# A change to a kernel

A Trainium2 kernel in Tile. Each change is traced through the code before it is run; then its result is given, and at the end why.

## The inputs

From the reference program:

~~~python
D_MODEL = 1024
BATCH = 1
SEQ = 256
DEPTH = 1
MIX_WIDTH = D_MODEL
MOBA_HEAD_DIM = 64
MOBA_WIDTH = MIX_WIDTH // 2
MOBA_HEADS = MOBA_WIDTH // MOBA_HEAD_DIM
MOBA_BLOCK = 256
MOBA_TOPK = 3
MOBA_Q_CHUNK = 64
GDN_HEAD_DIM = 128
GDN_WIDTH = MIX_WIDTH - MOBA_WIDTH
GDN_HEADS = GDN_WIDTH // GDN_HEAD_DIM
GDN_CONV = 4
GDN_CHUNK = 64
N_GROUPS = 4
EXPERTS_PER_GROUP = 8
EXPERT_TOPK = 2
EXPERT_FF = D_MODEL // 4
RMS_EPS = 1e-6
IN_SPLITS = (MOBA_WIDTH, MOBA_WIDTH, MOBA_WIDTH, 3 * GDN_WIDTH, GDN_WIDTH, GDN_HEADS, GDN_HEADS)
IN_PROJ_WIDTH = 3 * MOBA_WIDTH + 4 * GDN_WIDTH + 2 * GDN_HEADS
GRID_W = 64
CTX_LEN = 256
HEAD_DIM = 64
A_HEADS = 8
A_KV_HEADS = 2
A_WINDOW = 128
A_BLOCK = 128
B_HEADS = 8
NA_MAX_KH = 8
NA_KW = 16
NA_ROW_BLOCK = 2
A_WIDTH = A_HEADS * HEAD_DIM
A_KV_WIDTH = A_KV_HEADS * HEAD_DIM
B_WIDTH = B_HEADS * HEAD_DIM
MIX_WIDTH_2 = A_WIDTH + B_WIDTH
IN_COLS = A_WIDTH + 2 * A_KV_WIDTH + 3 * B_WIDTH
N_MOD = 6
ROPE_BASE = 10000.0
EPS = 1e-6
def setup_inputs(seed=0):
    out = dict(first_inputs(seed))
    for name, value in second_inputs(seed + 1).items():
        if name != "x":
            out[name + "_2"] = value
    return out
def setup_inputs(seed=0):
    import zlib
    import numpy as np
    out = dict(_drawn_inputs(seed))
    spreads = {}
    factors = {'gdn_norm': 3.549,
     'final_norm': 2.919,
     'b_mod_2': 3.455,
     'norm1_g_2': 6.725,
     'qn_a_2': 8.0,
     'kn_a_2': 8.0,
     'sink_a_2': 8.0,
     'qn_b_2': 8.0,
     'kn_b_2': 8.0,
     'rpb_b_2': 25.646,
     'on_a_2': 13.955,
     'on_b_2': 19.901,
     'norm2_g_2': 3.933}
    for name, (base, spread) in spreads.items():
        noise = np.random.default_rng([zlib.crc32(name.encode()), seed]).standard_normal(out[name].shape)
        drawn = base * np.exp(spread * noise) if base else spread * noise
        out[name] = __import__('jax').numpy.asarray(drawn.astype(out[name].dtype))
    for name, factor in factors.items():
        out[name] = (out[name] * factor).astype(out[name].dtype)
    return out
~~~

## The kernel

This version passes the check below. Parts that the changes do not touch are left out, as marked.

~~~python
from contextlib import ExitStack
import numpy as np
import concourse.bass as bass
import concourse.tile as tile
from concourse import mybir
from concourse._compat import with_exitstack
F32 = mybir.dt.float32
F32R = mybir.dt.float32r
BF16 = mybir.dt.bfloat16
AF = mybir.ActivationFunctionType
ALU = mybir.AluOpType
AX = mybir.AxisListType
PSUM = bass.MemoryType.PSUM
P = 128
D = 1024
EPS = 1e-6
NEG = -1.0e30
C_ID, C_TRI = 0, 128
C_IO = 256
C_DN = C_IO + 32
C_SP = C_DN + 8
C_BM = C_SP + 1
C_SL = C_BM + 4
C_ROPE = C_SL + 2
C_CM = C_ROPE + 256
C_J = C_CM + 64
C_W = C_J + P
def constants():
# ... lines 29 to 40 left out
    for tt in range(2):
        t = tt * P + i
        for half, pos in ((0, t // 64), (1, t % 64)):
# ... lines 44 to 53 left out
    for n in range(7):
        b = 1 << n
        same = (i[:, None] // (2 * b)) == (i[None, :] // (2 * b))
        m = same & ((i[:, None] // b) % 2 == 1) & ((i[None, :] // b) % 2 == 0)
        l[:, n] = m if n else m.T
    e = i[:32, None, None] == 4 * np.arange(8)[None, :, None] + (i // 32)[None, None, :]
    return {"cst": c, "lvl": l.reshape(P, -1), "cst2": e.reshape(32, -1).astype(np.float32)}
@with_exitstack
def tile_kernel(ctx: ExitStack, tc: tile.TileContext, I, out, dbg=None):
    nc = tc.nc
    PE, ACT, DVE, POOL, SP = nc.tensor, nc.scalar, nc.vector, nc.gpsimd, nc.sync
    const = ctx.enter_context(tc.tile_pool(name="const", bufs=1))
    ring = ctx.enter_context(tc.tile_pool(name="ring", bufs=NRING))
    pers = ctx.enter_context(tc.tile_pool(name="pers", bufs=1))
    pso = ctx.enter_context(tc.tile_pool(name="pso", bufs=1, space=PSUM))
    S_ = {}
    def open_stage(name, psum):
        st = ExitStack()
        S_["act"] = st.enter_context(tc.tile_pool(name="act_" + name, bufs=1, reuse_waits="tile"))
        if psum:
            S_["ps"] = st.enter_context(tc.tile_pool(name="ps_" + name, bufs=1, space=PSUM, reuse_waits="tile"))
        S_["banks"] = psum
        S_["tmp"] = S_["act"]
        S_["junk"] = {"a": ("g2", G2), "c": ("jk", 2), "d": ("prb2", 3)}[name]
        return st
    def at(shape, tag, name, bufs=1, dt=F32):
        return S_["act"].tile(shape, dt, tag=tag, name=name, bufs=bufs)
    def open_part(name, psum):
        st = ExitStack()
        S_["tmp"] = st.enter_context(tc.tile_pool(name="tmp_" + name, bufs=1, reuse_waits="tile"))
        S_["ps"] = st.enter_context(tc.tile_pool(name="ps_" + name, bufs=1, space=PSUM, reuse_waits="tile"))
        S_["banks"] = psum
        return st
    def tmp_(shape, tag, name, bufs=1, dt=F32):
        return S_["tmp"].tile(shape, dt, tag=tag, name=name, bufs=bufs)
    def pt_(shape, tag, name):
        return S_["ps"].tile(shape, F32, tag=tag, name=name, bufs=S_["banks"][tag])
    def psm(shape, name, tag="sm"):
        return pso.tile(shape, F32, tag=tag, name=name)
    def dump(name, ap):
        if dbg and name in dbg:
            SP.dma_start(dbg[name], ap)
    nblk = [0]
    def load_block(src, name, extra=0):
        nblk[0] += 1
        if extra and nblk[0] % (NRING + extra) < extra:
            t = at([P, 2048], "rx", name, bufs=extra)
        else:
            t = ring.tile([P, 2048], F32, tag="blk", name=name)
        v = t.rearrange("p (a b) -> p a b", a=src.shape[1])
        SP.dma_start(v, src)
        return v
    def cols(w, c0, n=256):
        return w[:, c0:c0 + n].rearrange("(p k) c -> p k c", k=8)
    def rows(w, r0):
        return w[r0:r0 + 256].rearrange("(k p) c -> p k c", p=P)
    def split_w(v, name):
        hi = at(list(v.shape), "whi", name + "h", bufs=2, dt=F32R)
        lo = at(list(v.shape), "wlo", name + "l", bufs=2, dt=F32R)
        ACT.activation(hi, v, AF.Copy)
        DVE.tensor_tensor(lo, v, hi, op=ALU.subtract)
        return hi, lo
    def mm3(ps, lh, ll, rh, rl, start, stop):
        PE.matmul(ps, lhsT=lh, rhs=rh, start=start, stop=False)
        PE.matmul(ps, lhsT=lh, rhs=rl, start=False, stop=False)
        PE.matmul(ps, lhsT=ll, rhs=rh, start=False, stop=stop)
    def bc(ap, n):
        return ap[..., None].to_broadcast(list(ap.shape) + [n])
    def bcast_dma(dst, src, n):
        POOL.dma_start(dst, bass.AP(tensor=src.tensor, offset=src.offset, ap=[[0, P], [1, n]]))
    def rstd_of(ssq, n, mean, eps, name):
        v = tmp_([P, n], "rv", name + "v", bufs=4)
        DVE.tensor_scalar(v, ssq, mean, eps, op0=ALU.mult, op1=ALU.add)
        r = tmp_([P, n], "rs", name, bufs=4)
        S_["pow"] = POOL.tensor_tensor(r, v, mhalf[:, :n], op=ALU.pow)
        return r
    def row_rstd(src, name):
        ssq = tmp_([P, 2], "ssq", name + "q", bufs=2)
        tag, n_ = S_["junk"]
        j0 = tmp_([P, D], tag, "jk0", bufs=n_, dt=BF16)
        j1 = tmp_([P, D], tag, "jk1", bufs=n_, dt=BF16)
        ACT.activation(j0, src[:, 0], AF.Square, accum_out=ssq[:, 0:1])
        DVE.scalar_tensor_tensor(j1, src[:, 1], 1.0, src[:, 1], op0=ALU.mult, op1=ALU.mult, accum_out=ssq[:, 1:2])
        return rstd_of(ssq, 2, 1.0 / D, EPS, name)
    def diags(r, name):
        dg = tmp_([P, 2, P], "dg", name, bufs=2)
        for tt in range(2):
            DVE.tensor_scalar(dg[:, tt], ident, r[:, tt:tt + 1], None, op0=ALU.mult)
        return dg
    def scaled_T(src, dg, tag):
        for kp in range(4):
            pt = pt_([P, 2, 256], tag, "pt")
            for kk in range(2):
                for tt in range(2):
                    PE.matmul(pt[:, kk, tt * P:(tt + 1) * P], lhsT=src[:, tt, 2 * kp + kk::8], rhs=dg[:, tt] if dg is not None else ident,
                              start=True, stop=True)
            for kk in range(2):
                yield 2 * kp + kk, pt[:, kk]
    stage = open_stage("a", {"pj": 2, "rec": 3, "tr": 1})
    cst = const.tile([P, C_W], F32)
    ident = cst[:, C_ID:C_ID + P]
    tri = cst[:, C_TRI:C_TRI + P]
    cols_ = const.tile([P, 4, 8], F32)
    gA, gF, gN1, gN2 = (cols_[:, i] for i in range(4))
    lvl = at([P, 7, P], "lvl", "lvl", dt=BF16)
    x = pers.tile([P, 2, D], F32, tag="x", name="x")
    xv = I["x"][0].rearrange("(a p) d -> p a d", p=P)
    for tt in range(2):
        SP.dma_start(x[:, tt], xv[:, tt])
    SP.dma_start(cst, I["cst"])
    SP.dma_start(gA, I["attn_norm"][0].rearrange("(p k) -> p k", k=8))
    ones1 = const.tile([P, 1], F32)
    DVE.memset(ones1, 1.0)
    mhalf = const.tile([P, 16], F32)
    DVE.memset(mhalf, -0.5)
    identb = const.tile([P, P], BF16)
    maskn = const.tile([P, P], BF16)
    maskc = const.tile([P, P], BF16)
    DVE.tensor_copy(identb, ident)
    DVE.tensor_scalar(maskn, tri, -NEG, NEG, op0=ALU.mult, op1=ALU.add)
    r0 = row_rstd(x, "r0")
    early = S_["pow"].ins
    dg = diags(r0, "dg0")
    hth = at([P, 8, 256], "hth", "hth", dt=F32R)
    htl = at([P, 8, 256], "htl", "htl", dt=F32R)
    for k, p in scaled_T(x, dg, "rec"):
        ACT.activation(hth[:, k], p, AF.Copy, scale=gA[:, k:k + 1])
        DVE.scalar_tensor_tensor(htl[:, k], p, gA[:, k:k + 1], hth[:, k], op0=ALU.mult, op1=ALU.subtract)
    w_in = I["w_in"][0]
    with tc.issue_after(early):
        cw48 = at([48, P], "cw48", "cw48")
        POOL.dma_start(cw48, I["conv_w"][0].rearrange("i (c p) -> (i c) p", p=P))
        wgab = at([P, 8, 8], "wgab", "wgab")
        POOL.dma_start(wgab, cols(w_in, 3584, 8))
        agd = const.tile([P, 8], F32)
        bcast_dma(agd[:, 0:4], I["A_log"], 4)
# ... lines 190 to 193 left out
        c2t = pers.tile([P, 2, 8], F32, tag="c2t", name="c2t")
        POOL.dma_start(c2t[:, 0], I["c_2"][0].rearrange("(p k) -> p k", k=8))
        POOL.dma_start(c2t[:, 1], I["c_ctx_2"].rearrange("(p k) -> p k", k=8))
        bmc = pers.tile([P, 6, 8], F32, tag="bmc", name="bmc")
        POOL.dma_start(bmc, I["b_mod_2"][0].rearrange("(s p k) -> p s k", s=6, k=8))
        for i, nm in enumerate(("ffn_norm", "norm1_g_2", "norm2_g_2")):
            POOL.dma_start(cols_[:, 1 + i], I[nm][0].rearrange("(p k) -> p k", k=8))
    pc = pt_([P, 48], "tr", "pc")
    PE.transpose(pc, cw48, cst[:48, C_ID:C_ID + 48])
    cw = const.tile([P, 4, 12], F32)
    DVE.tensor_copy(cw.rearrange("p a b -> p (a b)"), pc)
    sc2t = pers.tile([P, 2, 8], F32, tag="sc2t", name="sc2t")
    ACT.activation(sc2t, c2t, AF.Exp, scale=-1.0)
    DVE.tensor_scalar(sc2t, sc2t, 1.0, None, op0=ALU.add)
    DVE.reciprocal(sc2t, sc2t)
    DVE.tensor_tensor(sc2t, sc2t, c2t, op=ALU.mult)
    sil = pers.tile([P, 8, 2, 16], F32, tag="sil", name="sil")
# ... lines 211 to 214 left out
    mod = pers.tile([P, 6, 8, 2], F32, tag="mod", name="mod")
    w_mod = I["w_mod_2"][0]
    def mod_steps():
        for n in range(6):
            part = at([P, D], "part", "part")
            for half in range(2):
                p = psm([P, 512], "pmod", "mo")
                wm = w_mod[:, n * D + half * 512:n * D + half * 512 + 512].rearrange("(p k) c -> p k c", k=8)
                for kk in range(2):
                    w = load_block(wm[:, 4 * kk:4 * kk + 4], "wmod")
                    for j in range(4):
                        PE.matmul(p[32 * j:32 * j + 32], lhsT=sil[:, 4 * kk + j].rearrange("p a b -> p (a b)"), rhs=w[:, j],
                                  start=kk == 0, stop=kk == 1)
                    if kk == 0:
                        yield
                ACT.activation(part[:, half * 512:half * 512 + 512], p, AF.Copy)
                if half == 0:
                    yield
            p = psm([P, 8, 2], "pcol", "mo")
            for k in range(8):
                PE.matmul(p[:, k], lhsT=part[:, k::8], rhs=cst[:, C_SL:C_SL + 2], start=True, stop=True)
            DVE.tensor_tensor(mod[:, n], p, bc(bmc[:, n], 2), op=ALU.add)
            if n in (1, 4):
                DVE.scalar_tensor_tensor(mod[:, n], mod[:, n], 1.0, bc((gN1, gN2)[n // 4], 2), op0=ALU.add, op1=ALU.mult)
            yield
    MODA = [0, 0, 1, 1, 2, 2, 2, 2, 2, 2, 2, 2, 2, 2]
    mods = mod_steps()
    def more_mod(n=1):
        for _ in range(n):
            next(mods, None)
    gT = {}
    def proj_T(c0, name):
        hi, lo = split_w(load_block(cols(w_in, c0), name), name)
        for c in range(2):
            pp_ = pt_([P, 256], "pj", name + "p")
            cs = slice(c * P, (c + 1) * P)
            for k in range(8):
                mm3(pp_, hi[:, k, cs], lo[:, k, cs], hth[:, k], htl[:, k], k == 0, k == 7)
            yield c, pp_
        more_mod(MODA.pop(0))
    pss = psm([P, 2, 8], "pss")
    def gdn_proj(kind, base):
        for half in range(2):
            for c, pp_ in proj_T(1536 + (base + 2 * half) * P, f"w{kind}{half}"):
# ... lines 259 to 266 left out
                if c == 0:
                    gpair = at([P, 2, 256], "gv" if kind == "v" else "g2", f"g{kind}{half}", bufs=2 if kind == "v" else G2)
                o = gpair[:, c]
                DVE.scalar_tensor_tensor(o, th, 1.0, a, op0=ALU.add, op1=ALU.mult)
# ... lines 271 to 283 left out
    DVE.tensor_tensor(wgl, wgab, wgh, op=ALU.subtract)
# ... lines 285 to 290 left out
    for tt in range(2):
        PE.transpose(pg[:, tt], g8[:, tt * P:(tt + 1) * P], cst[:8, C_ID:C_ID + 8])
    expA = const.tile([P, 4], F32)
# ... lines 294 to 300 left out
    DVE.tensor_scalar(s, z, 2.0, None, op0=ALU.add)
    DVE.reciprocal(s, s)
    DVE.tensor_tensor(s, s, z, op=ALU.mult)
    DVE.tensor_tensor(s2, s, s, op=ALU.mult)
# ... lines 305 to 307 left out
    DVE.scalar_tensor_tensor(pp, pp, 1.0, s, op0=ALU.add, op1=ALU.mult)
    DVE.tensor_scalar(y, y, 0.0, None, op0=ALU.max)
    DVE.scalar_tensor_tensor(gg, pp, 2.0, y, op0=ALU.mult, op1=ALU.add)
    DVE.scalar_tensor_tensor(gg, gg, -1.0, expA[:, None, :].to_broadcast([P, 2, 4]), op0=ALU.mult, op1=ALU.mult)
    DVE.tensor_scalar(bt, bt, 1.0, None, op0=ALU.add)
# ... lines 313 to 336 left out
    BT, QT = {}, {}
    for h in range(4):
        pr = pt_([P, 256], "rec", "pr")
        for tt in range(2):
# ... lines 341 to 353 left out
    TW = {}
    for blk in range(2):
        bi = 2 * blk
        W = at([P, 4, P], "g2", f"W{blk}", bufs=G2)
        T = at([P, 4, P], "g2", f"T{blk}", bufs=G2)
# ... lines 359 to 366 left out
    for n in range(1, 7):
        for blk in range(2):
            T, W = TW[blk]
# ... lines 370 to 372 left out
            U = at([P, 4, P], "g2", "U", bufs=G2)
# ... lines 374 to 384 left out
    for tt in range(2):
# ... lines 386 to 390 left out
    py = pt_([P, 4, P], "rec", "py")
# ... lines 392 to 397 left out
    DVE.tensor_tensor(vt[1], vt[1], pb, op=ALU.subtract)
    py = pt_([P, 4, P], "rec", "py")
# ... lines 400 to 404 left out
    for tt in range(2):
# ... lines 406 to 419 left out
    DVE.tensor_tensor(c2, cc, cc, op=ALU.mult)
    DVE.tensor_tensor(c2, c2, oss, op=ALU.mult)
    ro = rstd_of(c2.rearrange("p a b -> p (a b)"), 8, 1.0 / P, EPS, "ro").rearrange("p (a b) -> p a b", a=2)
    DVE.scalar_tensor_tensor(cc, cc, 0.5, ro, op0=ALU.mult, op1=ALU.mult)
    def proj_tok(c0, name):
        hi, lo = split_w(load_block(cols(w_in, c0), name), name)
        p = pt_([P, 2, 256], "pj", name + "p")
        for tt in range(2):
            ts = slice(tt * P, (tt + 1) * P)
            for k in range(8):
                mm3(p[:, tt], hth[:, k, ts], htl[:, k, ts], hi[:, k], lo[:, k], k == 0, k == 7)
        more_mod(MODA.pop(0))
        return p
    zg = at([P, 2, 512], "e4", "zg", bufs=3)
    for half in range(2):
# ... lines 435 to 444 left out
        for half in range(2):
# ... lines 446 to 448 left out
    for half in range(2):
# ... lines 450 to 453 left out
    for tt in range(2):
# ... lines 455 to 457 left out
    for hp in range(2):
        pt = pt_([P, 2, 2, P], "tr", "pto")
        for hh in range(2):
            for tt in range(2):
# ... lines 462 to 465 left out
        DVE.tensor_tensor(mixl[:, ks], pv, mixh[:, ks], op=ALU.subtract)
    pm = pt_([P, P], "tr", "pm")
    PE.transpose(pm, tri, ident)
    DVE.tensor_scalar(maskc, pm, -NEG, NEG, op0=ALU.mult, op1=ALU.add)
    mst = at([P, 4, 3, 2, 2], "mst", "mst")
    for m in range(4):
        prs = []
        st = mst[:, m]
        for s_ in range(2):
            rs = slice(64 * s_, 64 * s_ + 64)
            sc = pt_([P, 3, P], "rec", "sc")
            PE.matmul(sc[:, 0], lhsT=mqT[rs, m, 0:P], rhs=mkT[rs, m, 0:P], start=True, stop=False)
            PE.matmul(sc[:, 0], lhsT=identb, rhs=maskc, start=False, stop=True)
            s12 = sc[:, 1:3].rearrange("p a b -> p (a b)")
            PE.matmul(s12, lhsT=mqT[rs, m, P:256], rhs=mkT[rs, m], start=True, stop=False)
            PE.matmul(sc[:, 2], lhsT=identb, rhs=maskc, start=False, stop=True)
            pr_ = at([P, 3, P], "g2", "prb", bufs=G2)
            for qt, (a, b) in enumerate(((0, 1), (1, 3))):
# ... lines 484 to 490 left out
        for s_ in range(2):
            rs = slice(64 * s_, 64 * s_ + 64)
            dgm = at([P, 2, P], "dg", "dgm", bufs=2)
            for qt in range(2):
                DVE.tensor_scalar(dgm[:, qt], ident, st[:, 2, s_, qt:qt + 1], None, op0=ALU.mult)
            pt = pt_([P, 3, P], ("tr", "rec")[s_], "ptp")
            for j in range(3):
                PE.matmul(pt[:, j], lhsT=prs[s_][:, j], rhs=dgm[:, min(j, 1)], start=True, stop=True)
            pT = at([P, 3, P], "g2", "pTs", bufs=G2)
            (DVE.tensor_copy if s_ else ACT.copy)(pT, pt)
            vs = slice((2 * m + s_) * 64, (2 * m + s_) * 64 + 64)
            PE.matmul(pe_[rs], lhsT=mv[:, 0, vs], rhs=pT[:, 0:2].rearrange("p a b -> p (a b)"), start=True, stop=False)
            PE.matmul(pe_[rs, P:256], lhsT=mv[:, 1, vs], rhs=pT[:, 2], start=False, stop=True)
        ACT.activation(mixh[:, m], pe_, AF.Copy)
        DVE.tensor_tensor(mixl[:, m], pe_, mixh[:, m], op=ALU.subtract)
    po2 = [pt_([P, 512], ("pj", "pj", "rec", "rec")[i], f"po{i}") for i in range(4)]
    for n_, kb in enumerate((2, 3, 0, 1)):
        hi, lo = split_w(load_block(rows(I["w_out"][0], kb * 256), f"wo{kb}"), f"wo{kb}")
        for kk in range(2):
            k = 2 * kb + kk
            for tt in range(2):
                for nh in range(2):
                    ns = slice(nh * 512, nh * 512 + 512)
                    ts = slice(tt * P, (tt + 1) * P)
                    mm3(po2[2 * tt + nh], mixh[:, k, ts], mixl[:, k, ts], hi[:, kk, ns], lo[:, kk, ns],
                        n_ == 0 and kk == 0, n_ == 3 and kk == 1)
    for tt in range(2):
        for nh in range(2):
# ... lines 519 to 524 left out
    stage = open_stage("c", None)
    part = open_part("c1", {"gu": 2, "y": 2, "tr": 1})
    wr = tmp_([P, 8, 36], "wr", "wr")
    ACT.dma_start(wr[:, :, 0:4], I["w_group"][0].rearrange("(p k) c -> p k c", k=8))
# ... lines 529 to 532 left out
    DVE.tensor_tensor(trisb, tri, ident, op=ALU.subtract)
# ... lines 534 to 536 left out
    pl = psm([P, 2, 36], "pl")
    for k, p in scaled_T(x, None, "gu"):
        if k % 2:
            DVE.tensor_scalar(hT[:, k], p, gF[:, k:k + 1], None, op0=ALU.mult)
        else:
            ACT.activation(hT[:, k], p, AF.Copy, scale=gF[:, k:k + 1])
    r1 = row_rstd(x, "r1")
    pl36 = psm([36, 256], "pl36")
    for k in range(8):
        PE.matmul(pl36, lhsT=wr[:, k], rhs=hT[:, k], start=k == 0, stop=k == 7)
# ... lines 547 to 549 left out
    for tt in range(2):
        PE.transpose(pl[:, tt], l36[:, tt * P:(tt + 1) * P], cst[:36, C_ID:C_ID + 36])
    ctr = [0]
    def sm(shape, name, dt=F32):
        ctr[0] += 1
        return tmp_(shape, f"{name}{ctr[0]}", name, dt=dt)
    L = sm([P, 2, 36], "L")
    for tt in range(2):
# ... lines 558 to 561 left out
    def first_max(v, n, dn, name):
        m = sm([P, 2], name + "m")
        DVE.tensor_reduce(m, v, axis=AX.X, op=ALU.max)
        e = sm([P, 2, n], name + "e")
        DVE.tensor_tensor(e, v, bc(m, n), op=ALU.is_equal)
        DVE.tensor_tensor(e, e, dn, op=ALU.mult)
        f = sm([P, 2], name + "f")
        DVE.tensor_reduce(f, e, axis=AX.X, op=ALU.max)
        o = sm([P, 2, n], name + "o")
        DVE.tensor_tensor(o, dn, bc(f, n), op=ALU.is_equal)
        return m, o
    gm, ohg = first_max(gl, 4, dn4, "g")
    ge = sm([P, 2, 4], "ge")
    DVE.tensor_tensor(ge, gl, bc(gm, 4), op=ALU.subtract)
    ACT.activation(ge, ge, AF.Exp)
    ig4 = sm([P, 2, 4, 8], "ig4")
    DVE.tensor_tensor(ig4, el, bc(ohg, 8), op=ALU.mult)
# ... lines 579 to 582 left out
    DVE.scalar_tensor_tensor(ig2, oh1, NEG, ig, op0=ALU.mult, op1=ALU.add)
    m2_, oh2 = first_max(ig2, 8, dn8, "t2")
    sel8 = sm([P, 2, 8], "sel8")
    DVE.tensor_tensor(sel8, oh1, oh2, op=ALU.add)
    sel = sm([P, 2, 4, 8], "sel")
    selb = sm([P, 2, 32], "selb", BF16)
    for tt in range(2):
        DVE.tensor_tensor(sel[:, tt], bc(ohg[:, tt], 8), sel8[:, tt][:, None, :].to_broadcast([P, 4, 8]), op=ALU.mult)
    sel = sel.rearrange("p a g e -> p a (g e)")
    DVE.tensor_copy(selb, sel)
    prk = psm([P, 2, 32], "prk")
    PE.matmul(prk[:, 0], lhsT=trisb, rhs=selb[:, 0], start=True, stop=True)
    PE.matmul(prk[:, 1], lhsT=onesb, rhs=selb[:, 0], start=True, stop=False)
    PE.matmul(prk[:, 1], lhsT=trisb, rhs=selb[:, 1], start=False, stop=True)
    rrp = at([P, 2, 32], "rrp", "rrp")
    DVE.scalar_tensor_tensor(rrp, prk, 1.0, sel, op0=ALU.add, op1=ALU.mult)
    pgr = sm([P, 2], "pgr")
    DVE.tensor_reduce(pgr, ge, axis=AX.X, op=ALU.add)
    e2 = sm([P, 2], "e2")
    DVE.tensor_tensor(e2, m2_, m1_, op=ALU.subtract)
    ACT.activation(e2, e2, AF.Exp)
    den = sm([P, 2], "den")
    DVE.scalar_tensor_tensor(den, e2, 1.0, pgr, op0=ALU.add, op1=ALU.mult)
    DVE.reciprocal(den, den)
    wth = sm([P, 2, 8], "wth")
    DVE.tensor_tensor(wth, oh2, bc(e2, 8), op=ALU.mult)
    DVE.tensor_tensor(wth, wth, oh1, op=ALU.add)
    DVE.tensor_tensor(wth, wth, bc(den, 8), op=ALU.mult)
    comb = at([P, 2, 4, 8], "comb", "comb")
    for tt in range(2):
        DVE.tensor_tensor(comb[:, tt], bc(ohg[:, tt], 8), wth[:, tt][:, None, :].to_broadcast([P, 4, 8]), op=ALU.mult)
    comb = comb.rearrange("p a g e -> p a (g e)")
    ovm = sm([P, 2, 32], "ovm")
    DVE.tensor_scalar(ovm, rrp, 32.5, None, op0=ALU.is_gt)
    ovc = sm([P, 2, 32], "ovc")
    DVE.tensor_tensor(ovc, ovm, comb, op=ALU.mult)
    ovn = sm([P, 1], "ovn")
    DVE.tensor_reduce(ovn, ovm, axis=AX.XY, op=ALU.add)
    pov = psm([1, 1], "pov")
    PE.matmul(pov, lhsT=ovn, rhs=ones1, start=True, stop=True)
    ovi = sm([1, 1], "ovi", mybir.dt.int32)
    DVE.tensor_copy(ovi, pov)
    def wexp(w, e, k, name):
        return load_block(w[e // 8, e % 8].rearrange("(p k) c -> p k c", k=k), name, RX)
    wg_, wu_, wd_ = I["w_gate"][0], I["w_up"][0], I["w_down"][0]
    hs = tmp_([P, 2, D], "e8", "hs")
    hhi = at([P, 2, D], "hhi", "hhi", dt=F32R)
    hlo = at([P, 2, D], "hlo", "hlo", dt=F32R)
    S = at([P, 2, 32, 32], "S", "S", dt=F32R)
    io = cst[:, C_IO:C_IO + 32]
    for g in range(4):
        for tt in range(2):
            DVE.tensor_tensor(S[:, tt, 8 * g:8 * g + 8], io[:, None, :].to_broadcast([P, 8, 32]),
                              bc(rrp[:, tt, 8 * g:8 * g + 8], 32), op=ALU.is_equal)
    with tc.high_priority(offset=HP):
        for tt in range(2):
            DVE.tensor_scalar(hs[:, tt], x[:, tt], r1[:, tt:tt + 1], None, op0=ALU.mult)
            ACT.activation(hhi[:, tt], hs[:, tt], AF.Copy)
            DVE.tensor_tensor(hlo[:, tt], hs[:, tt], hhi[:, tt], op=ALU.subtract)
    S = S.rearrange("p a e s -> p a (e s)")
    kvw = {}
    first = [wexp(wg_, j, 8, "eg") for j in range(4)] + [wexp(wu_, j, 8, "eu") for j in range(4)] + [wexp(wd_, j, 2, "ed") for j in range(4)]
    nov = nc.values_load(ovi, min_val=0, max_val=512)
    with tc.If(nov > 0):
        with tc.For_i(0, 32, 1) as e:
            def wov(w, k):
                src = w.rearrange("g e (p k) c -> (g e) p k c", k=k)[bass.ds(e, 1)].rearrange("e p k c -> (e p) k c")
                v = tmp_([P, 2048], "ov", "ov", bufs=3).rearrange("p (a b) -> p a b", a=k)
                SP.dma_start(v, src)
                return v
            oc = tmp_([P, 2, 1], "oc", "oc")
            DVE.tensor_tensor(oc, ovc[:, :, bass.ds(e, 1)], r1[:, :, None], op=ALU.mult)
            wv = [wov(wg_, 8), wov(wu_, 8)]
            hids = []
            for tt in range(2):
                ts = slice(tt * P, (tt + 1) * P)
                pgu = pt_([P, 2, 256], "gu", "pgu")
                for half in range(2):
                    for k in range(8):
                        PE.matmul(pgu[:, half], lhsT=hT[:, k, ts], rhs=wv[half][:, k], start=k == 0, stop=k == 7)
                sg = tmp_([P, 256], "sg", "sg", bufs=2)
                ACT.activation(sg, pgu[:, 0], AF.Silu, scale=r1[:, tt:tt + 1])
                DVE.scalar_tensor_tensor(sg, sg, oc[:, tt], pgu[:, 1], op0=ALU.mult, op1=ALU.mult)
                pt = pt_([P, 2, P], "tr", "pth")
                for k2 in range(2):
                    PE.transpose(pt[:, k2], sg[:, k2::2], ident)
                hid = tmp_([P, 2, P], "hid", "hid", bufs=2)
                ACT.activation(hid, pt, AF.Copy)
                hids.append(hid)
            wd = wov(wd_, 2)
            for tt in range(2):
                for nh in range(2):
# ... lines 675 to 679 left out
    part.close()
    part = open_part("c2", {"gu": 2, "y": 2, "tr": 1, "cx": 1})
    def gather(g):
        xg = tmp_([P, 8, 256], "xg", f"xg{g}", bufs=2)
        for kp in range(4):
            p = pt_([P, 2, 256], "y", "pgat")
            for kk in range(2):
                k = 2 * kp + kk
                n = 0
                for tt in range(2):
                    for hx in (hhi, hlo):
                        PE.matmul(p[:, kk], lhsT=hx[:, tt, k::8], rhs=S[:, tt, g * 256:g * 256 + 256],
                                  start=n == 0, stop=n == 3)
                        n += 1
            for kk in range(2):
                k = 2 * kp + kk
                if kk:
                    DVE.tensor_scalar(xg[:, k], p[:, kk], gF[:, k:k + 1], None, op0=ALU.mult)
                else:
                    ACT.activation(xg[:, k], p[:, kk], AF.Copy, scale=gF[:, k:k + 1])
        return xg
    xg = gather(0)
    combh = at([P, 2, 32], "combh", "combh", dt=F32R)
    combl = at([P, 2, 32], "combl", "combl", dt=F32R)
    DVE.tensor_copy(combh, comb)
    DVE.tensor_tensor(combl, comb, combh, op=ALU.subtract)
    pcw = psm([P, 8, 4], "pcw")
    for u in range(8):
        n = 0
        for tt in range(2):
            for cx in (combh, combl):
                PE.matmul(pcw[:, u], lhsT=S[:, tt, u * P:(u + 1) * P], rhs=cx[:, tt, 4 * u:4 * u + 4],
                          start=n == 0, stop=n == 3)
                n += 1
# ... lines 714 to 716 left out
    DVE.tensor_reduce(cwt, cwm, axis=AX.X, op=ALU.add)
    prt = psm([32, 256], "prt")
    for tt in range(2):
# ... lines 720 to 722 left out
    ST = at([P, 8, 256], "ST", "ST", dt=F32R)
    for u in range(8):
        p = psm([P, 256], "pst")
        PE.matmul(p, lhsT=esel[:, u * P:(u + 1) * P], rhs=rrT, start=True, stop=True)
        DVE.tensor_scalar(ST[:, u], p, cst[:, C_SP:C_SP + 1], None, op0=ALU.is_equal)
    gq64 = pers.tile([P, 4, 64], F32, tag="gq64", name="gq64")
    for i, nm in enumerate(("qn_a_2", "kn_a_2", "qn_b_2", "kn_b_2")):
        bcast_dma(gq64[:, i], I[nm], 64)
    gcol = pers.tile([P, 4], F32, tag="gcol", name="gcol")
# ... lines 732 to 737 left out
    def head_norm(p, nh, dst, name):
        src = p.rearrange("p t (n d) -> p t n d", d=64)
        sq = tmp_([P, 2, nh, 64], "hsq", "hsq", bufs=2)
        ACT.activation(sq, src, AF.Square)
        ss = tmp_([P, 2, nh], "hss", "hss", bufs=4)
        DVE.tensor_reduce(ss, sq, axis=AX.X, op=ALU.add)
        r = rstd_of(ss.rearrange("p a b -> p (a b)"), 2 * nh, 1.0 / 64, EPS, name).rearrange("p (a b) -> p a b", a=2)
        DVE.tensor_tensor(dst, src, bc(r, 64), op=ALU.mult)
    rope = cst[:, C_ROPE:C_ROPE + 256].rearrange("p (t s c) -> p t s c", t=2, s=2)
    def do_rope(src, nh, i, dst):
        t2 = tmp_([P, 2, nh, 64], "hsq", "rt2", bufs=2)
        cosg, sing = rgt[:, i, :, 0], rgt[:, i, :, 1]
        for h in range(2):
            for b in range(2):
                o, i_ = 32 * h + 16 * b, 32 * h + 16 * (1 - b)
                DVE.tensor_tensor(t2[:, :, :, o:o + 16], src[:, :, :, i_:i_ + 16],
                                  sing[:, :, None, o:o + 16].to_broadcast([P, 2, nh, 16]), op=ALU.mult)
        DVE.tensor_tensor(dst, src, cosg[:, :, None, :].to_broadcast([P, 2, nh, 64]), op=ALU.mult)
        DVE.tensor_tensor(dst, dst, t2, op=ALU.add)
    def kv_a(p, s, tag):
        DVE.tensor_copy(va[s], p[:, :, P:256])
        kn_ = tmp_([P, 2, 2, 64], "qn_", "kn_", bufs=2)
        head_norm(p[:, :, 0:P], 2, kn_, "rka")
        if s == 0:
            kr = tmp_([P, 2, 2, 64], "qn_", "kr", bufs=2)
            do_rope(kn_, 2, 1, kr)
            kn_ = kr
        kd = tmp_([P, 2, 2, 2, 64], "kd", "kd")
        for tt in range(2):
            DVE.tensor_copy(kd[:, tt], kn_[:, tt][:, :, None, :].to_broadcast([P, 2, 2, 64]))
        pt = pt_([P, 2, 256], tag, "pka")
        for kvh in range(2):
            for tt in range(2):
                PE.transpose(pt[:, kvh, tt * P:(tt + 1) * P], kd[:, tt, kvh].rearrange("p a b -> p (a b)"), ident)
        if s == 0:
            ACT.activation(kTa[s], pt, AF.Copy)
        else:
            ACT.activation(kTa[s], pt, AF.Copy, scale=gcol[:, 1:2])
    def qk_heads(p, half, dst, gi, tag, rope_=False):
        n_ = tmp_([P, 2, 4, 64], "qn_", "qn_", bufs=2)
        head_norm(p, 4, n_, "rq")
        if rope_:
            n2 = tmp_([P, 2, 4, 64], "qn_", "qr_", bufs=2)
            do_rope(n_, 4, 0, n2)
            n_ = n2
        pt = pt_([P, 2, 256], tag, "pqk")
        for tt in range(2):
            for m in range(2):
                PE.transpose(pt[:, m, tt * P:(tt + 1) * P], n_[:, tt, 2 * m:2 * m + 2].rearrange("p a b -> p (a b)"), ident)
        if rope_:
            ACT.activation(dst[:, 2 * half:2 * half + 2], pt, AF.Copy)
        else:
            ACT.activation(dst[:, 2 * half:2 * half + 2], pt, AF.Copy, scale=gcol[:, gi:gi + 1])
    kTa, kTb, va, vb = [None] * 2, [None] * 2, [None] * 2, [None] * 2
    def kv_tiles(s, make):
        kTa[s] = make([P, 2, 256], f"kTa{s}")
        kTb[s] = make([P, 4, 256], f"kTb{s}")
        va[s] = make([P, 2, P], f"va{s}")
        vb[s] = make([P, 2, 512], f"vb{s}")
    kvc = ctx.enter_context(tc.tile_pool(name="kvc", bufs=1, side="right", reuse_waits="tile"))
    kv_tiles(1, lambda shape, nm: kvc.tile(shape, F32, tag=nm, name=nm))
    w_in2 = I["w_in_2"][0]
    for u in range(8):
        if u % 2 == 0 and u:
            xg = gather(u // 2)
        gw = first[:4] if u == 0 else [wexp(wg_, 4 * u + j, 8, "eg") for j in range(4)]
        uw = first[4:8] if u == 0 else [wexp(wu_, 4 * u + j, 8, "eu") for j in range(4)]
        dw = first[8:] if u == 0 else [wexp(wd_, 4 * u + j, 2, "ed") for j in range(4)]
        if u == 7:
            for c0 in (512, 1280, 1536, 1792, 2048):
                kvw[c0] = load_block(cols(w_in2, c0), f"kv{c0}")
        pgu = pt_([P, 2, 256], "gu", "pgu")
        o = (u % 2) * P
        for half, ww in ((0, gw), (1, uw)):
            for k in range(8):
                for j in range(4):
                    PE.matmul(pgu[32 * j:32 * j + 32, half], lhsT=xg[:, k, o + 32 * j:o + 32 * j + 32], rhs=ww[j][:, k],
                              start=k == 0, stop=k == 7)
        sg = tmp_([P, 256], "sg", "sg", bufs=2)
        ACT.activation(sg, pgu[:, 0], AF.Silu)
        DVE.scalar_tensor_tensor(sg, sg, cwt[:, u:u + 1], pgu[:, 1], op0=ALU.mult, op1=ALU.mult)
        pt = pt_([P, 2, P], "tr", "pth")
        for k2 in range(2):
            PE.transpose(pt[:, k2], sg[:, k2::2], ident)
        hid = tmp_([P, 2, P], "hid", "hid", bufs=2)
        ACT.activation(hid, pt, AF.Copy)
        yh = tmp_([P, 2, 512], "yh", "yh", dt=F32R)
        yl = tmp_([P, 2, 512], "yl", "yl", dt=F32R)
        for nh in range(2):
            py = pt_([P, 512], "y", "pyd")
            for k2 in range(2):
                for j in range(4):
                    PE.matmul(py[32 * j:32 * j + 32], lhsT=hid[:, k2, 32 * j:32 * j + 32],
                              rhs=dw[j][:, k2, nh * 512:nh * 512 + 512], start=k2 == 0, stop=k2 == 1)
            ACT.activation(yh[:, nh], py, AF.Copy)
            DVE.tensor_tensor(yl[:, nh], py, yh[:, nh], op=ALU.subtract)
            for tt in range(2):
                p = psm([P, 512], "psc", ("sm", "mo")[tt])
                PE.matmul(p, lhsT=ST[:, u, tt * P:(tt + 1) * P], rhs=yh[:, nh], start=True, stop=False)
                PE.matmul(p, lhsT=ST[:, u, tt * P:(tt + 1) * P], rhs=yl[:, nh], start=False, stop=True)
                ns = slice(nh * 512, nh * 512 + 512)
                DVE.tensor_tensor(x[:, tt, ns], x[:, tt, ns], p, op=ALU.add)
        if u == 6:
            cx = tmp_([P, 2, D], "xg", "cx", bufs=2)
            for tt in range(2):
                SP.dma_start(cx[:, tt], I["ctx_2"][0][tt * P:(tt + 1) * P])
            dg = diags(row_rstd(cx, "rc"), "dgc")
            hcT = at([P, 8, 256], "hhi", "hcT")
            for k, p in scaled_T(cx, dg, "cx"):
                DVE.tensor_scalar(hcT[:, k], p, mod[:, 1, k, 1:2], mod[:, 0, k, 1:2], op0=ALU.mult, op1=ALU.add)
    def proj_ctx(c0, name):
        p = pt_([P, 2, 256], "cx", name + "p")
        for tt in range(2):
            for k in range(8):
                PE.matmul(p[:, tt], lhsT=hcT[:, k, tt * P:(tt + 1) * P], rhs=kvw[c0][:, k], start=k == 0, stop=k == 7)
        return p
    kv_a(proj_ctx(512, "cka"), 1, "tr")
    for half in range(2):
        qk_heads(proj_ctx(1280 + 256 * half, "ckb"), half, kTb[1], 3, "tr")
    for half in range(2):
        DVE.tensor_copy(vb[1][:, :, half * 256:half * 256 + 256], proj_ctx(1792 + 256 * half, "cvb"))
    part.close()
    stage.close()
    stage = open_stage("d", {"big": 4, "tr": 2})
    fB = at([P, D], "g1B", "fB")
    bcast_dma(fB, I["final_norm"], D)
    r2 = row_rstd(x, "r2")
    for tt in range(2):
        DVE.scalar_tensor_tensor(x[:, tt], x[:, tt], r2[:, tt:tt + 1], fB, op0=ALU.mult, op1=ALU.mult)
    dump("X", x)
    rgt = at([P, 2, 2, 2, 64], "rg", "rg")
    for i in range(2):
        for tt in range(2):
            DVE.tensor_tensor(rgt[:, i, tt, 0], rope[:, tt, 0], gq64[:, i], op=ALU.mult)
            rs_ = rope[:, tt, 1].rearrange("p (h b c) -> p h b c", h=2, b=2)
            ro_ = rgt[:, i, tt, 1].rearrange("p (h b c) -> p h b c", h=2, b=2)
            gsw = gq64[:, i].rearrange("p (h b c) -> p h b c", h=2, b=2)
            for b in range(2):
                DVE.tensor_tensor(ro_[:, :, b], rs_[:, :, b], gsw[:, :, 1 - b], op=ALU.mult)
    sinkB = at([P, 8], "sinkB", "sinkB")
    bcast_dma(sinkB, I["sink_a_2"], 8)
    nsink = at([P, 8], "nsink", "nsink")
    DVE.tensor_scalar(nsink, sinkB, -1.0, None, op0=ALU.mult)
    on8 = at([8, P], "on8", "on8")
    ACT.dma_start(on8[0:4], I["on_a_2"][0].rearrange("(m p) -> m p", p=P))
    ACT.dma_start(on8[4:8], I["on_b_2"][0].rearrange("(m p) -> m p", p=P))
    pon = psm([P, 8], "pon")
    PE.transpose(pon, on8, cst[:8, C_ID:C_ID + 8])
    onT = at([P, 8], "onT", "onT")
    DVE.tensor_copy(onT, pon)
    bias = at([P, 8, 6, 64], "bias", "bias")
    rpb = I["rpb_b_2"]
    for half, row0 in ((0, 5), (1, 4)):
        for h in range(8):
            SP.dma_start(bias[64 * half:64 * half + 64, h],
                           bass.AP(tensor=rpb.tensor, offset=rpb.offset + h * 465 + row0 * 31 - 48,
                                   ap=[[1, 64], [31, 6], [1, 64]]))
    def mod_T(src, name, g, sh):
        dg = diags(row_rstd(src, name), "dg" + name)
        hi = at([P, 8, 256], "hth", "hi" + name, dt=F32R)
        lo = at([P, 8, 256], "htl", "lo" + name, dt=F32R)
        for k, p in scaled_T(src, dg, "tr"):
            t = at([P, 256], "mt", "mt", bufs=3)
            DVE.tensor_scalar(t, p, g[:, k, 0:1], sh[:, k, 0:1], op0=ALU.mult, op1=ALU.add)
            ACT.activation(hi[:, k], t, AF.Copy)
            DVE.tensor_tensor(lo[:, k], t, hi[:, k], op=ALU.subtract)
        return hi, lo
    hth, htl = mod_T(x, "rl", mod[:, 1], mod[:, 0])
    def row_bc(col, tag, name):
        t = at([P, D], tag, name)
        v = t.rearrange("p (q k) -> p k q", k=8)
        for kb in range(2):
            p = pt_([P, 4, P], "big", "prb")
            for k in range(4):
                PE.matmul(p[:, k], lhsT=col[:, 4 * kb + k:4 * kb + k + 1].to_broadcast([P, P]), rhs=ident, start=True, stop=True)
            ACT.activation(v[:, 4 * kb:4 * kb + 4], p, AF.Copy)
        return t
    kv_tiles(0, lambda shape, nm: at(shape, nm, nm))
    qTa = at([P, 4, 256], "qTa", "qTa")
    qTb = at([P, 4, 256], "qTb", "qTb")
    def proj_lat(c0, name):
        hi, lo = split_w(kvw[c0] if c0 in kvw else load_block(cols(w_in2, c0), name), name)
        p = pt_([P, 2, 256], "big", name + "p")
        for tt in range(2):
            ts = slice(tt * P, (tt + 1) * P)
            for k in range(8):
                mm3(p[:, tt], hth[:, k, ts], htl[:, k, ts], hi[:, k], lo[:, k], k == 0, k == 7)
        return p
    kv_a(proj_lat(512, "lka"), 0, "tr")
    for half in range(2):
        qk_heads(proj_lat(1280 + 256 * half, "lkb"), half, kTb[0], 3, "tr")
    for half in range(2):
        DVE.tensor_copy(vb[0][:, :, half * 256:half * 256 + 256], proj_lat(1792 + 256 * half, "lvb"))
    for half in range(2):
        qk_heads(proj_lat(256 * half, "lqa"), half, qTa, 0, "tr", True)
    for half in range(2):
        qk_heads(proj_lat(768 + 256 * half, "lqb"), half, qTb, 2, "tr")
    g1B = row_bc(mod[:, 2, :, 0], "g1B", "g1B")
    cm = cst[:, C_CM:C_CM + 64]
    bf = bias.rearrange("p h r c -> p (h r) c")
# ... lines 938 to 941 left out
    for typ in range(2):
        qT_ = (qTa, qTb)[typ]
        for m in range(4):
            po_ = psm([P, 256], "po", "mo")
            for qt in range(2):
# ... lines 947 to 949 left out
                for s in (1, 0):
                    for s_ in range(2):
                        rs = slice(64 * s_, 64 * s_ + 64)
                        kk_ = kTa[s][rs, m // 2] if typ == 0 else kTb[s][rs, m]
                        PE.matmul(scs[s_][:, s], lhsT=qT_[rs, m, ts], rhs=kk_, start=True, stop=s == 1)
                prs = []
                for s_ in range(2):
                    h = 2 * m + s_
                    sc = scs[s_]
                    if typ == 0:
                        PE.matmul(sc[:, 0, (1 - qt) * P:(2 - qt) * P], lhsT=identb, rhs=(maskc, maskn)[qt], start=False, stop=True)
                    else:
                        PE.matmul(sc[:, 0], lhsT=cst[:, C_J:C_J + P],
                                  rhs=bias[:, h, 2 - 2 * qt:6 - 2 * qt].rearrange("p r c -> p (r c)"), start=False, stop=True)
                    DVE.tensor_reduce(t_[:, 0, s_:s_ + 1], sc, axis=AX.XY, op=ALU.max)
                if typ == 0:
                    DVE.scalar_tensor_tensor(t_[:, 0], t_[:, 0], -0.125, nsink[:, 2 * m:2 * m + 2], op0=ALU.mult, op1=ALU.min)
                    DVE.tensor_tensor(t_[:, 3], sinkB[:, 2 * m:2 * m + 2], t_[:, 0], op=ALU.add)
                    ACT.activation(t_[:, 3], t_[:, 3], AF.Exp)
                else:
                    DVE.tensor_scalar(t_[:, 0], t_[:, 0], -0.125, None, op0=ALU.mult)
                for s_ in range(2):
# ... lines 972 to 978 left out
                for s_ in range(2):
                    dgp = at([P, P], "dgp", "dgp", bufs=4)
                    POOL.tensor_scalar(dgp, ident, t_[:, 2, s_:s_ + 1], None, op0=ALU.mult)
                    pt = pt_([P, 4, P], "tr", "ptp")
                    pf = prs[s_].rearrange("p s (a b) -> p (s a) b", b=P)
                    for j in range(4):
                        PE.matmul(pt[:, j], lhsT=pf[:, j], rhs=dgp, start=True, stop=True)
                    pT = at([P, 4, P], "pT2", "pT2", bufs=4)
                    (DVE.tensor_copy if s_ else ACT.copy)(pT, pt)
                    pTs.append(pT)
                for j in range(4):
                    for s_ in range(2):
                        h = 2 * m + s_
                        if typ == 0:
                            v_ = va[j // 2][:, j % 2, (m // 2) * 64:(m // 2) * 64 + 64]
                        else:
                            v_ = vb[j // 2][:, j % 2, h * 64:h * 64 + 64]
                        PE.matmul(po_[64 * s_:64 * s_ + 64, ts], lhsT=v_, rhs=pTs[s_][:, j], start=j == 0, stop=j == 3)
            k = 4 * typ + m
# ... lines 998 to 1010 left out
    for typ in range(2):
        pq_ = [pt_([P, 512], "big", f"pq{i}") for i in range(4)]
        for kb in range(2 * typ, 2 * typ + 2):
            hi, lo = split_w(load_block(rows(w_out2, kb * 256), f"wq{kb}"), f"wq{kb}")
            for kk in range(2):
                k = 2 * kb + kk
# ... lines 1017 to 1021 left out
        for tt in range(2):
            for nh in range(2):
                ns = slice(nh * 512, nh * 512 + 512)
                rr = rab[:, 2 * typ + tt:2 * typ + tt + 1]
                if typ == 0:
                    ACT.activation(tmp[:, tt, ns], pq_[2 * tt + nh], AF.Copy, scale=rr)
                else:
                    DVE.scalar_tensor_tensor(tmp[:, tt, ns], pq_[2 * tt + nh], rr, tmp[:, tt, ns], op0=ALU.mult, op1=ALU.add)
                    DVE.tensor_tensor(tmp[:, tt, ns], tmp[:, tt, ns], g1B[:, ns], op=ALU.mult)
                    DVE.tensor_tensor(x[:, tt, ns], x[:, tt, ns], tmp[:, tt, ns], op=ALU.add)
    g2B = row_bc(mod[:, 5, :, 0], "qTa", "g2B")
    hth, htl = mod_T(x, "rf", mod[:, 4], mod[:, 3])
    pf_ = [pt_([P, 512], "big", f"pf{i}") for i in range(4)]
    def ffn_up(b):
        ps_ = []
        for nm, w in (("fg", I["w_gate_2"][0]), ("fu", I["w_up_2"][0])):
            hi, lo = split_w(load_block(cols(w, 256 * b), nm), nm)
            p = pt_([P, 2, 256], "tr", "p" + nm)
            for c in range(2):
# ... lines 1041 to 1046 left out
        DVE.tensor_tensor(sg, sg, ps_[1], op=ALU.mult)
# ... lines 1048 to 1050 left out
        DVE.tensor_tensor(fl, sg, fh, op=ALU.subtract)
        return fh, fl
    def ffn_down(b, fh, fl):
        dh, dl = split_w(load_block(rows(I["w_down_2"][0], 256 * b), "fd"), "fd")
        for c in range(2):
            for tt in range(2):
                for nh in range(2):
                    ns = slice(nh * 512, nh * 512 + 512)
                    ts = slice(tt * P, (tt + 1) * P)
                    mm3(pf_[2 * tt + nh], fh[:, c, ts], fl[:, c, ts], dh[:, c, ns], dl[:, c, ns],
                        b == 0 and c == 0, b == 10 and c == 1)
# ... lines 1062 to 1066 left out
    for tt in range(2):
# ... lines 1068 to 1073 left out
NRING = 8
RX = 4
G2 = 15
HP = 0
_INS = ['x', 'attn_norm', 'w_in', 'conv_w', 'A_log', 'dt_bias', 'gdn_norm', 'w_out', 'ffn_norm',
# ... lines 1079 to 1081 left out
_OUTS = [((1, 256, 1024), 'float32')]
def kernel(**inputs):
# ... lines 1084 to 1092 left out
    for name, value in given.items():
        a = _np.ascontiguousarray(value)
        arrays[f"in_{name}_dram"] = a
        args[name] = nc.dram_tensor(f"in_{name}_dram", a.shape, _mybir.dt.from_np(a.dtype), kind="ExternalInput").ap()
    shape, dtype = _OUTS[0]
    out = nc.dram_tensor("out_0_dram", shape, _mybir.dt.from_np(_np.dtype(dtype)), kind="ExternalOutput").ap()
# ... lines 1099 to 1103 left out
~~~

## The check

Each version is built for the chip and then run in the instruction-level simulator with its race detector on. The run must end, and the outputs must be finite and agree with the reference within bounds. A version can fail by a data race, a semaphore race, a deadlock, NaN or inf, wrong values, a read of memory that it has not written, or a refusal by the build. The simulator fills memory that was never written with NaN and refuses most reads of bytes that still belong to an earlier tile. Tile gives a tile its slot at its first write; tiles of one tag take their slots in the order in which the code first writes them, while other ready work may be reordered; a deadlock over slots is found when the kernel is built.

## Change 1, to the kernel above

~~~diff
--- before.py
+++ after.py
@@ -797,15 +797,44 @@
     kvc = ctx.enter_context(tc.tile_pool(name="kvc", bufs=1, side="right", reuse_waits="tile"))
     kv_tiles(1, lambda shape, nm: kvc.tile(shape, F32, tag=nm, name=nm))
     w_in2 = I["w_in_2"][0]
+    def ctx_norm():
+        cx = load_block(I["ctx_2"][0].rearrange("(a p) d -> p a d", p=P), "cx")
+        dg = diags(row_rstd(cx, "rc"), "dgc")
+        t = at([P, 8, 256], "hhi", "hcT")
+        for k, p in scaled_T(cx, dg, "cx"):
+            DVE.tensor_scalar(t[:, k], p, mod[:, 1, k, 1:2], mod[:, 0, k, 1:2], op0=ALU.mult, op1=ALU.add)
+        return t
+    def proj_ctx(c0, name):
+        p = pt_([P, 2, 256], "cx", name + "p")
+        for tt in range(2):
+            for k in range(8):
+                PE.matmul(p[:, tt], lhsT=hcT[:, k, tt * P:(tt + 1) * P], rhs=kvw[c0][:, k], start=k == 0, stop=k == 7)
+        return p
+    def ctx_heads():
+        kv_a(proj_ctx(512, "cka"), 1, "tr")
+        yield
+        for half in range(2):
+            qk_heads(proj_ctx(1280 + 256 * half, "ckb"), half, kTb[1], 3, "tr")
+            yield
+        for half in range(2):
+            DVE.tensor_copy(vb[1][:, :, half * 256:half * 256 + 256], proj_ctx(1792 + 256 * half, "cvb"))
+            yield
+    ctxh = ctx_heads()
     for u in range(8):
-        if u % 2 == 0 and u:
-            xg = gather(u // 2)
+        if u == 2:
+            xg = gather(1)
+        if u == 4:
+            xg, xg3 = gather(2), gather(3)
+            hcT = ctx_norm()
+        if u == 6:
+            xg = xg3
+        if u >= 5:
+            for c0 in ((512, 1280), (1536, 1792), (2048,))[u - 5]:
+                kvw[c0] = load_block(cols(w_in2, c0), f"kv{c0}")
+                next(ctxh)
         gw = first[:4] if u == 0 else [wexp(wg_, 4 * u + j, 8, "eg") for j in range(4)]
         uw = first[4:8] if u == 0 else [wexp(wu_, 4 * u + j, 8, "eu") for j in range(4)]
         dw = first[8:] if u == 0 else [wexp(wd_, 4 * u + j, 2, "ed") for j in range(4)]
-        if u == 7:
-            for c0 in (512, 1280, 1536, 1792, 2048):
-                kvw[c0] = load_block(cols(w_in2, c0), f"kv{c0}")
         pgu = pt_([P, 2, 256], "gu", "pgu")
         o = (u % 2) * P
         for half, ww in ((0, gw), (1, uw)):
@@ -837,25 +866,6 @@
                 PE.matmul(p, lhsT=ST[:, u, tt * P:(tt + 1) * P], rhs=yl[:, nh], start=False, stop=True)
                 ns = slice(nh * 512, nh * 512 + 512)
                 DVE.tensor_tensor(x[:, tt, ns], x[:, tt, ns], p, op=ALU.add)
-        if u == 6:
-            cx = tmp_([P, 2, D], "xg", "cx", bufs=2)
-            for tt in range(2):
-                SP.dma_start(cx[:, tt], I["ctx_2"][0][tt * P:(tt + 1) * P])
-            dg = diags(row_rstd(cx, "rc"), "dgc")
-            hcT = at([P, 8, 256], "hhi", "hcT")
-            for k, p in scaled_T(cx, dg, "cx"):
-                DVE.tensor_scalar(hcT[:, k], p, mod[:, 1, k, 1:2], mod[:, 0, k, 1:2], op0=ALU.mult, op1=ALU.add)
-    def proj_ctx(c0, name):
-        p = pt_([P, 2, 256], "cx", name + "p")
-        for tt in range(2):
-            for k in range(8):
-                PE.matmul(p[:, tt], lhsT=hcT[:, k, tt * P:(tt + 1) * P], rhs=kvw[c0][:, k], start=k == 0, stop=k == 7)
-        return p
-    kv_a(proj_ctx(512, "cka"), 1, "tr")
-    for half in range(2):
-        qk_heads(proj_ctx(1280 + 256 * half, "ckb"), half, kTb[1], 3, "tr")
-    for half in range(2):
-        DVE.tensor_copy(vb[1][:, :, half * 256:half * 256 + 256], proj_ctx(1792 + 256 * half, "cvb"))
     part.close()
     stage.close()
     stage = open_stage("d", {"big": 4, "tr": 2})
~~~

### Trace

1. The hunks in order.
- Hunk 1 adds `ctx_norm` (ring tag "blk", `tmp_` tags ssq/jk/rv/rs/dg, PSUM "cx", act tag "hhi"). It moves `proj_ctx` above the loop and wraps the context heads in the generator `ctx_heads`.
- Still hunk 1: at `u == 4` both `gather(2)` and `gather(3)` run (tag "xg", 2 slots), then `ctx_norm`. The five kv loads spread over u=5,6,7, each followed by `next(ctxh)`. The u==7 load group goes.
- Hunk 2 removes the `cx` block at u==6, which used "xg", and the context heads after the loop.

2. Names and generator steps. Does each `kvw[c0]` exist before its reader?
- u=5: load 512, next → `kv_a(proj_ctx(512...))`; load 1280, next → `qk_heads` half 0, reading 1280.
- u=6: load 1536, next → half 1 reads 1280+256=1536; load 1792, next → vb half 0 reads 1792.
- u=7: load 2048, next → vb half 1 reads 1792+256=2048.
- That is five nexts on five yields, so no StopIteration and no head is skipped. `hcT` is a closure variable assigned at u=4, before the first next. `kTb[1]`, `va[1]` and `vb[1]` come from `kv_tiles(1, ...)` above. `gcol` is set earlier, partly in unseen lines that do not move. `rgt` is read only by `do_rope`, and s is 1 here.

3. Shapes of cx. `I["ctx_2"][0].rearrange("(a p) d -> p a d")` is [128,2,1024]. `load_block` views its [P,2048] tile with a=2, giving [128,2,1024], equal to the two old DMAs row for row. `row_rstd` reads `src[:, 0]` and `src[:, 1]`; `scaled_T` reads `src[:, tt, 2*kp+kk::8]`, 128 columns. Operands are legal and fully written by one DMA.

4. xg slots. xg0 serves u=0,1; xg1 serves u=2,3; at u=4 `gather(2)` takes the slot of xg0 and `gather(3)` that of xg1, whose last reader is u=3's gate/up matmuls, earlier in the code. u=4,5 read xg2, u=6,7 read xg3 through `xg = xg3`. With `o = (u % 2)*P` the column halves match: u=6 reads 0..127, u=7 reads 128..255. The old third user, cx, is gone, so two tiles fit two slots. Values agree: `gather(3)` uses S columns 768..1023 as before.

5. hhi slot. `hcT` takes tag "hhi" with one buffer. Would it be placed while `hhi` is still needed? The last readers of `hhi` are gathers 0..3, and `gather(3)` now stands just before `ctx_norm`. All readers precede the first write of `hcT` in code, so Tile's release orders them. The sizes are 8*256*4 = 8192 bytes and 2*1024*4 = 8192. Last reads of `hcT` are the 2048 projection at u=7.

6. Does `mod` exist at u=4? Columns 0 and 1 are made by `mod_steps` n=0,1, four yields each, so eight steps. `MODA` visibly supplies 0+0+1+1+2*10 = 22 over its entries, all in stage a. n=0 and 1 are complete well before.

7. PSUM. Stage c2 has gu 2, y 2, tr 1, cx 1 = 6 banks, plus "sm" and "mo" = 8. "cx" holds four pairs from `scaled_T`, then five projections, each read out before the next is first written. "tr" inside `kv_a` and `qk_heads` comes before that iteration's `pth`: transposes, then the ACT copy, then release. PE never needs a second "tr" or "cx" tile while holding one. Accumulation groups in `proj_ctx` run tt then k, one at a time, start on k==0; complete groups in one bank do not disturb each other's finished data.

8. Ring slots, the likeliest deadlock. Kv blocks go to "blk" (8 slots) and stay live until `proj_lat` in stage d splits them. Expert blocks go to "rx" when `nblk % 12 < 4`, so of 12 consecutive loads 4 are rx and 8 ring.
- u=4: cx takes one slot, freed after its squares and transposes, which depend on nothing later.
- u=5: two kv held, six left; any group of four fits.
- u=6: four held, four left; a group of four ring blocks fits and is freed by its matmuls before the next group.
- u=7: five held, three left. The four rx residues are contiguous and touch at most two of the three groups, so one group is wholly ring and needs four slots. Does that lock up?

9. Following that count. The text before the change also loads five kv blocks ahead of the same twelve at u=7, so it has 5+4=9 against 8 whatever the phase, and yet it builds. The count must therefore treat a kv block as held too long. `split_w(kvw[c0])` in `proj_lat` needs neither `x` nor `hth`; it needs at least the block and a slot of "whi"/"wlo", which have two buffers. Ready work may be reordered, so the splits of 512 and 1280 can run ahead and free two slots: three held, five left, and a group of four fits.

10. Does the change take that escape away? A kv block also needs its context projection before release. Formerly those projections stood after the loop; now they stand ahead of u=7's expert matmuls, so they depend on less. Could the stage d addresses overlap something newly late? The tags of tmp_c2 first appear in the same order (xg and hsq ahead of the loop, sg, hid, yh, yl at u=0, then ssq, jk and the rest), with equal sizes and counts. The act tags are the same. `hhi`, `hlo` and `S` finish earlier than before, and `hcT` ends before u=7's gate matmuls. The extra `nblk` step from cx only shifts which group is all ring. No new hold appears at u=7.

11. Engines and neighbours. `POOL.tensor_tensor` for pow reads SBUF only. The removed block carried no manual waits. `kvc` tiles, on their own side, are written from u=5 and read only in stage d. The x updates are untouched. DMA completion is tracked by Tile's semaphores, so moving SP loads adds no unordered pair.

12. Weighing. No missing write, wrong index or new PSUM bank was found; arithmetic is the same with operands produced earlier. The riskiest new access is the long hold of 512 and 1280 from u=5 in the eight-slot ring; it closes by `proj_ctx` preceding u=7's loads and by the "whi" split with `bufs=2` being free to run early, as it must before the change. Some risk stays in the scheduler's choice among ready work. The forecast is a pass.

Verdict before the run: it passes the check (chance of passing: 80 in 100).

### Result

The version deadlocked.

~~~text
DeadlockException: Deadlock detected!
Tile eu_3921 (needed by I-3922, InstDMACopy from kernel.py::104) is waiting for a slot of tag 'blk' of pool 'ring' (bufs=8); all of that tag's slots are held by eu_3915, eu_3917, eu_3919, kv1280_3523, kv1536_3695, kv1792_3730, kv2048_3887, kv512_3484.
If the tiles on a line above must be live at the same time, raise bufs= for their tag or give some of them another tag.
  line 1109, in kernel: with _tile.TileContext(nc, schedule_with_timeline_sim=True) as tc:
~~~

## Trying a fix

The message has `eu_3921`, the last of four `eu` blocks, waiting for a `blk` slot. Three of that group and `kv512`, `kv1280`, `kv1536`, `kv1792`, `kv2048` hold all eight. The up matmuls read all four `ww[j]` for each `k`, so 5 + 4 = 9 slots are needed. The kv blocks stay held until `proj_lat` splits them. Step 8 raised this count, but step 9 dismissed it by placing the old kv loads ahead of u=7's twelve; the removed lines stood after `dw`. The change moved them ahead. At most four kv blocks may precede a whole ring group. Loading 2048 after `dw`, its old place, supplies that and leaves the other four loads spread. Its projection must follow that load, so the fifth `next(ctxh)` goes after the loop.

~~~diff
--- before.py
+++ after.py
@@ -829,6 +829,6 @@
         if u == 6:
             xg = xg3
-        if u >= 5:
-            for c0 in ((512, 1280), (1536, 1792), (2048,))[u - 5]:
+        if u in (5, 6):
+            for c0 in ((512, 1280), (1536, 1792))[u - 5]:
                 kvw[c0] = load_block(cols(w_in2, c0), f"kv{c0}")
                 next(ctxh)
@@ -836,4 +836,6 @@
         uw = first[4:8] if u == 0 else [wexp(wu_, 4 * u + j, 8, "eu") for j in range(4)]
         dw = first[8:] if u == 0 else [wexp(wd_, 4 * u + j, 2, "ed") for j in range(4)]
+        if u == 7:
+            kvw[2048] = load_block(cols(w_in2, 2048), "kv2048")
         pgu = pt_([P, 2, 256], "gu", "pgu")
         o = (u % 2) * P
@@ -867,4 +869,5 @@
                 ns = slice(nh * 512, nh * 512 + 512)
                 DVE.tensor_tensor(x[:, tt, ns], x[:, tt, ns], p, op=ALU.add)
+    next(ctxh)
     part.close()
     stage.close()
~~~

At u=6 and u=7 four kv blocks leave four ring slots, enough for any group of four, whatever the `nblk` phase. Up blocks free slots for down blocks, and those make room for `kv2048`. The generator still gets five `next` calls before `part.close()`, while `hcT` and PSUM tag "cx" are available. The fit is exact, with no spare slot, and moving one load shifts the `rx` phase of u=7. A second fault may still be hidden, but the counts favour a pass. Chance of passing: 85 in 100.

The patched version passed the check.

The pass bears out the order chosen: the patched version, not run on a chip, builds with four kv blocks ahead of u=7's experts and the fifth behind them. It cures the fault. It gives up the early load of `kv2048` and puts the last context projection back behind the loop. The slot choice in `load_block`, by `nblk`, may be another place to mend. The three hunks were tested together, so none is proven alone.

## Why change 1 failed

The rule is slot arithmetic from the code: tiles of the tag that take their slots before a loop's blocks and are held past that loop, plus the largest group that one interleaved matmul loop needs at once, must fit in `bufs`. Here `for k in range(8): for j in range(4)` reads all four blocks at k = 0, so none is released early. Before the change the experts' loads came first, so they got their slots and released them without waiting for a kv block.

On a chip. The build stops while the instructions are being ordered, so no program exists and nothing reaches a chip.

The trace in hindsight. Step 8 reached the right sum, "one group is wholly ring and needs four slots", with three left. Step 9 dismissed it by claiming that the earlier text "also loads five kv blocks ahead of the same twelve". The order of the removed lines refutes that before any run.

Step 9 also concluded that stage d splits would run early and free slots. That ready work may be reordered makes this possible at most; only the misread order made it look necessary. The message still lists `kv512` and `kv1280` among the holders. Step 10's "No new hold appears at u=7" falls too: all five kv loads then preceded the last gates.

Step 10 also names only the cx load as shifting `nblk`. The five kv loads, which the change puts ahead of u=7's experts, shift it too, but in every phase one group still needs four ring slots. Step 12 rests on the same early split. The patched version passed with kv loads at u=5 and u=6 kept, so it was the fifth block ahead of the last experts that mattered.

To carry over. When a change moves long-held loads ahead of other loads of the same tag, add the held tiles to the largest group of that tag that one interleaved matmul loop needs at once, and compare with `bufs`. Before using the old kernel as proof that the sum is harmless, check on which side of those loads the old lines stood.
